# A change to a kernel

A Trainium2 kernel in raw Bass. Each change is traced through the code before it is run; then its result is given, and at the end why.

## The inputs

From the reference program:

~~~python
D_MODEL = 1024
BATCH = 1
SEQ = 256
DEPTH = 1
DEC_BATCH = 8
DEC_SEQ = 4
PAST_LEN = 256
PAGE_SIZE = 128
HEAD_DIM = 64
DSA_GROUPS = ((128, 1), (512, 4), (2048, 16))
DSA_HEADS = 4
DSA_BLOCK = 128
MOBA_HEADS = 4
MOBA_BLOCK = 256
MOBA_TOPK = 3
MOBA_Q_CHUNK = 64
ROT_DIM = HEAD_DIM // 4
ROPE_THETA = 500000.0
D_FF = -(-8 * D_MODEL // (3 * 256)) * 256
N_DSA_GROUPS = len(DSA_GROUPS)
DSA_WIDTH = N_DSA_GROUPS * DSA_HEADS * HEAD_DIM
DSA_OUT = DSA_HEADS * HEAD_DIM
MOBA_WIDTH = MOBA_HEADS * HEAD_DIM
W_IN_SPLITS = [DSA_WIDTH, 2 * DSA_WIDTH, 3 * DSA_WIDTH, 3 * DSA_WIDTH + MOBA_WIDTH,
               3 * DSA_WIDTH + 2 * MOBA_WIDTH, 3 * DSA_WIDTH + 3 * MOBA_WIDTH,
               3 * DSA_WIDTH + 3 * MOBA_WIDTH + D_MODEL]
W_IN_COLS = 3 * DSA_WIDTH + 3 * MOBA_WIDTH + 2 * D_MODEL
LN_EPS = 1e-5
ALPHA = (2 * DEPTH) ** 0.25
BETA = (8 * DEPTH) ** -0.25
kernel_name = "dilated_moba_gated_deepnorm_decoder_step"
_drawn_inputs = setup_inputs
def setup_inputs(seed: int = 0) -> dict:
    key = jax.random.key(seed)
    ks = jax.random.split(key, 24)
    f32 = jnp.float32
    nrm = lambda k, shape, s: jax.random.normal(k, shape, f32) * s
    n_pages = PAST_LEN // PAGE_SIZE
    n_used = DEC_BATCH * n_pages
    n_phys = n_used + max(1, n_used // 4)
    page_table = jax.random.permutation(ks[0], n_phys)[:n_used].reshape(DEC_BATCH, n_pages).astype(jnp.int32)
    lw = [min(w, PAST_LEN) for w, _ in DSA_GROUPS]
    return {
        'x_prompt': nrm(ks[1], (BATCH, SEQ, D_MODEL), 1.0),
        'x_sample': nrm(ks[2], (DEC_BATCH, DEC_SEQ, D_MODEL), 1.0),
        'cache_kv_a0': nrm(ks[3], (DEPTH, DEC_BATCH, lw[0], 2, DSA_HEADS, HEAD_DIM), 1.0),
        'cache_kv_a1': nrm(ks[4], (DEPTH, DEC_BATCH, lw[1], 2, DSA_HEADS, HEAD_DIM), 1.0),
        'cache_kv_a2': nrm(ks[5], (DEPTH, DEC_BATCH, lw[2], 2, DSA_HEADS, HEAD_DIM), 1.0),
        'cache_kv_b': nrm(ks[6], (DEPTH, n_phys, PAGE_SIZE, 2, MOBA_HEADS, HEAD_DIM), 1.0),
        'page_table': page_table,
        'c_prompt': nrm(ks[7], (BATCH, D_MODEL), 1.0),
        'c_sample': nrm(ks[8], (DEC_BATCH, D_MODEL), 1.0),
        'w_ada': nrm(ks[9], (DEPTH, D_MODEL, 6 * D_MODEL), 0.5 * D_MODEL ** -0.5),
        'b_ada': nrm(ks[10], (DEPTH, 6 * D_MODEL), 0.02),
        'w_in': nrm(ks[11], (DEPTH, D_MODEL, W_IN_COLS), D_MODEL ** -0.5),
        'w_pa': nrm(ks[12], (DEPTH, DSA_OUT, D_MODEL), DSA_OUT ** -0.5),
        'w_pb': nrm(ks[13], (DEPTH, MOBA_WIDTH, D_MODEL), MOBA_WIDTH ** -0.5),
        'w_o': nrm(ks[14], (DEPTH, D_MODEL, D_MODEL), BETA * D_MODEL ** -0.5),
        'ln1_g': 1.0 + nrm(ks[15], (DEPTH, D_MODEL), 0.02),
        'ln1_b': nrm(ks[16], (DEPTH, D_MODEL), 0.02),
        'w_up': nrm(ks[17], (DEPTH, D_MODEL, 2 * D_FF), D_MODEL ** -0.5),
        'w_down': nrm(ks[18], (DEPTH, D_FF, D_MODEL), BETA * D_FF ** -0.5),
        'ln2_g': 1.0 + nrm(ks[19], (DEPTH, D_MODEL), 0.02),
        'ln2_b': nrm(ks[20], (DEPTH, D_MODEL), 0.02),
    }
def setup_inputs(seed=0):
    import zlib
    import numpy as np
    out = dict(_drawn_inputs(seed))
    spreads = {}
    factors = {'cache_kv_b': 6.395, 'ln1_g': 7.707, 'ln1_b': 7.771, 'ln2_g': 8.014, 'ln2_b': 8.339}
    for name, (base, spread) in spreads.items():
        noise = np.random.default_rng([zlib.crc32(name.encode()), seed]).standard_normal(out[name].shape)
        drawn = base * np.exp(spread * noise) if base else spread * noise
        out[name] = __import__('jax').numpy.asarray(drawn.astype(out[name].dtype))
    for name, factor in factors.items():
        out[name] = (out[name] * factor).astype(out[name].dtype)
    return out
~~~

## The kernel

This version passes the check below. Parts that the changes do not touch are left out, as marked.

~~~python
import math
from contextlib import ExitStack
import concourse.bass as bass
from concourse import mybir
from concourse.alu_op_type import AluOpType as ALU
F32 = mybir.dt.float32
F32R = mybir.dt.float32r
ACT = mybir.ActivationFunctionType
D = 1024
KT = D // 128
PROMPT = 256
DEC_B, DEC_T = 8, 4
SAMPLE = DEC_B * DEC_T
TOK = PROMPT + SAMPLE
# ... lines 15 to 17 left out
E = 64
ROT = E // 4
THETA = 500000.0
D_FF = -(-8 * D // (3 * 256)) * 256
# ... lines 22 to 29 left out
RAW = 3
SPLIT = 4
N_ADA0 = 8
MIX0 = N_ADA0
GATE0 = MIX0 + 24
# ... lines 35 to 38 left out
UP0 = ADA2 + 2
# ... lines 40 to 67 left out
    b, _, t = row_of(np.arange(128))
# ... lines 69 to 83 left out
C_MS = 256 + 2 * TOK
# ... lines 85 to 90 left out
C_SEL = C_SELM + 8
C_END = C_SEL + SAMPLE
def constants():
# ... lines 94 to 98 left out
    c[:, C_MS:C_MS + 832] = sample_mask()
# ... lines 100 to 104 left out
    c[:, C_EPS] = EPS
    b, h, t = row_of(np.arange(128))
    c[:, C_SELM:C_SELM + 8] = (b // 4 * 4 + h)[:, None] == np.arange(8)[None, :]
# ... lines 108 to 118 stand in the diff
    return t[:, bass.ds(blk, 1), :].rearrange("p a t -> p (a t)")
class Count:
    def __init__(self, sem):
        self.sem, self.n = sem, 0
# ... lines 123 to 125 left out
def q_blk(g, hp):
    return 2 * g + hp if g < 3 else 18 + hp
def k_blk(g, hp):
    return 6 + 2 * g + hp if g < 3 else 20 + hp
# ... lines 130 to 133 left out
UNITS = [(0, t, (h,)) for t in (1, 0) for h in range(4)] + [(1, t, (h, h + 1)) for t in (1, 0) for h in (0, 2)]
N_UNITS = len(UNITS)
def rows_before(u):
    return sum(len(heads) for _, _, heads in UNITS[:u])
def keys_of(u):
    br, t, _ = UNITS[u]
# ... lines 140 to 142 left out
def build(nc, x_prompt, x_sample, cache_a, cache_rows, cache_b, page_table, c_prompt, c_sample, w_ada, b_ada, w_in,
# ... lines 144 to 147 left out
    at = [(base + 63) // 64 * 64]
    def sb(name, shape, dt=F32, offset=None):
        size = 4
        for n in shape[1:]:
            size *= n
        if offset is None:
            offset = at[0]
            at[0] += (size + 31) // 32 * 32
        return nc.alloc_sbuf_tensor_at(name, list(shape), dt, offset=offset), offset
    xT, _ = sb("xT", [128, KT, TOK])
    act_hi, _ = sb("act_hi", [128, KT, TOK], F32R)
    act_lo, _ = sb("act_lo", [128, KT, TOK], F32R)
    raw, _ = sb("raw", [128, RAW, 2048])
    w_hi, _ = sb("w_hi", [128, SPLIT, 1024], F32R)
    w_lo, _ = sb("w_lo", [128, SPLIT, 1024], F32R)
# ... lines 163 to 173 stand in the diff
    c_hl, _ = sb("c_hl", [128, KT, 18], F32R)
    small, _ = sb("small", [128, 128])
    rows, _ = sb("rows", [64, 128])
    pages, _ = sb("pages", [1, DEC_B * N_PAGES], mybir.dt.int32)
    x_tok, _ = sb("x_tok", [128, 3, D], F32, o_tok)
# ... lines 179 to 184 stand in the diff
    oT_hi, _ = sb("oT_hi", [128, 4, TOK], F32R, o_kT)
    oT_lo, _ = sb("oT_lo", [128, 4, TOK], F32R, o_qz)
    assert 4 * TOK <= 2 * 832 and 4 * TOK <= 4 * 2 * 4 * 48
    f_hi, _ = sb("f_hi", [128, FT, TOK], F32R, o_qkvg)
    f_lo, _ = sb("f_lo", [128, FT, TOK], F32R, o_qkvg + FT * TOK * 4)
    assert o_qkvg + 2 * FT * TOK * 4 <= o_tok
    ln_rows, _ = sb("ln_rows", [128, 2, D], F32, o_tok)
    y_tok, _ = sb("y_tok", [128, 3, D], F32, o_tok + 2 * D * 4)
    silu_t, _ = sb("silu_t", [128, 2, TOK], F32, o_tmp)
    f_t, _ = sb("f_t", [128, 2, TOK], F32, o_tmp + 2 * TOK * 4)
    rstd, _ = sb("rstd", [128, TOK], F32, o_tmp + 4 * TOK * 4)
    h_t, _ = sb("h_t", [128, 2, TOK], F32, o_tmp + 5 * TOK * 4)
    k_early, _ = sb("k_early", [128, 6, 256], F32, o_qkvg + 24 * TOK * 4)
    k_late, _ = sb("k_late", [128, 6, 256], F32, o_tmp + 3 * 768 * 4)
    v_more, _ = sb("v_more", [128, 6, 256], F32, o_kT)
    o_masked, _ = sb("o_masked", [128, 2, 512], F32, o_qkvg + 8 * TOK * 4)
    gated, _ = sb("gated", [128, 4, TOK], F32, o_tmp)
    shift, _ = sb("shift", [128, TOK], F32, o_tmp)
    off_mean, _ = sb("off_mean", [128, TOK], F32, o_tmp + TOK * 4)
    off_sq, _ = sb("off_sq", [128, TOK], F32, o_tmp + 2 * TOK * 4)
    h2_t, _ = sb("h2_t", [128, KT, TOK], F32, o_qkvg + 16 * TOK * 4)
    rope_t, _ = sb("rope_t", [128, 2, TOK], F32, o_tmp)
    ctok, _ = sb("ctok", [9, D], F32, o_tmp)
    c_t, _ = sb("c_t", [128, KT, 9], F32, o_tmp + 8 * TOK * 4)
    lnp, _ = sb("lnp", [128, 80])
    st6, _ = sb("st6", [128, 3, 4, 6])
    ident = cst[:, C_ID:C_ID + 128]
    ones = cst[:, C_ONE:C_ONE + 128]
    assert at[0] <= nc.sbuf_usable_end
    psum = nc.alloc_psum_tensor("psum", [128, 8, 512], F32)
    def sem(name):
        return nc.alloc_semaphore(name)
    const_in, x_in, c_in, rows_in, pages_in = sem("const_in"), sem("x_in"), sem("c_in"), sem("rows_in"), sem("pages_in")
    ln_rows_in = sem("ln_rows_in")
# ... lines 219 to 225 stand in the diff
    c_silu, c_hi, c_ready = sem("c_silu"), sem("c_hi"), sem("c_ready")
    x_ready_act, x_ready_dve = sem("x_ready_act"), sem("x_ready_dve")
# ... lines 228 to 232 left out
    qz_zero, qz_ready = sem("qz_zero"), sem("qz_ready")
    tok_turned, v_tok, k_tok = sem("tok_turned"), sem("v_tok"), sem("k_tok")
    kt_turned, kt_x, kt_y, scored_s = sem("kt_turned"), sem("kt_x"), sem("kt_y"), sem("scored_s")
    max_s, exp_s, prob_s = sem("max_s"), sem("exp_s"), sem("prob_s")
    probT_turned, probT_s, pv_s = sem("probT_turned"), sem("probT_s"), sem("pv_s")
# ... lines 238 to 252 left out
    masks_in, new_keys = sem("masks_in"), sem("new_keys")
# ... lines 254 to 265 left out
    MIX_TRIPS = 4
# ... lines 267 to 277 left out
    def raw_half(n_static_slot, hh, by_rows):
        if by_rows:
# ... lines 280 to 292 stand in the diff
        return t[:, slot, :].rearrange("p (k n) -> p k n", k=8)
    def split_hi(act, nb, slot4, rslot, hh, need, by_rows=False):
        act.wait_ge(raw_in[rslot], need)
        if not isinstance(nb, int) or nb >= SPLIT:
            act.wait_ge(half_used, nb - SPLIT + 1)
        nc.scalar.activation(part(w_hi, slot4, by_rows), raw_half(rslot, hh, by_rows), ACT.Copy).then_inc(hi_ready, 1)
# ... lines 299 to 312 left out
    def hi_static(act, nb):
        if nb in ALL:
            _, s, r, hh, by, need = ALL[nb]
            split_hi(act, nb, s, r, hh, need, by)
    def lo_static(dve, nb):
        if nb in ALL:
            _, s, r, hh, by, need = ALL[nb]
            split_lo(dve, nb, s, r, hh, by)
    PAB_BANK = (0, 1, 6, 3)
    SHIFT_BLOCKS = 2
# ... lines 323 to 328 left out
    def _(sp):
        sp.dma_start(cst[:, 0:C_COS], const[:, 0:C_COS]).then_inc(const_in, 16)
        sp.dma_start(ctok[0:1, :], c_prompt).then_inc(c_in, 16)
        sp.dma_start(ctok[1:9, :], c_sample).then_inc(c_in, 16)
        def load(n, slot, src, dst, first_use):
            if not first_use:
                sp.wait_ge(lo_ready, halves_of(n - RAW + 1))
            sp.dma_start(dst, src).then_inc(raw_in[slot], 16)
        for n in range(MIX0):
# ... lines 338 to 344 left out
            if n == 3:
                sp.dma_start(x_tok[:, 0:2, :], x_prompt.rearrange("a (t p) d -> p (a t) d", p=128)).then_inc(x_in, 16)
                sp.dma_start(x_tok[0:SAMPLE, 2, :], x_sample.rearrange("b t d -> (b t) d")).then_inc(x_in, 16)
        load(MIX0, MIX0 % RAW, w_in_v[:, :, 0:256], raw8(MIX0 % RAW), False)
        sp.dma_start(cst[:, C_COS:C_MS], const[:, C_COS:C_MS]).then_inc(tables_in, 16)
        def mix_loads(i):
            for k in range(6):
                col = sp.snap((i * 3 + (k // 2 if k % 2 == 0 else N_ADA0 + k // 2)) * 256)
                sp.wait_ge(lo_ready, i * 12 + 2 * (MIX0 + k - RAW + 1))
                sp.sem_inc(sp_past, 1)
                src = (w_in_v if k % 2 == 0 else w_ada_v)[:, :, bass.ds(col, 256)]
                sp.dma_start(raw8((MIX0 + k) % RAW), src).then_inc(raw_in[(MIX0 + k) % RAW], 16)
        def mix_load_first(k):
            n, col = MIX0 + k, 256 * (k // 2 if k % 2 == 0 else N_ADA0 + k // 2)
# ... lines 359 to 376 stand in the diff
                load(n, n % RAW, w_in_v[:, :, col:col + 256], raw8(n % RAW), False)
            elif n < PAB0:
                j = 20 + n - ADA1
                load(n, n % RAW, w_ada_v[:, :, 256 * j:256 * j + 256], raw8(n % RAW), False)
            elif n < WO0:
                j = n - PAB0
                dst = raw[:, n % RAW, :].rearrange("p (k n) -> p k n", k=4)
                load(n, n % RAW, w_pa_v[:, :, 512 * j:512 * j + 512], dst[:, 0:2, :], False)
                sp.dma_start(dst[:, 2:4, :], w_pb_v[:, :, 512 * j:512 * j + 512]).then_inc(raw_in[n % RAW], 16)
            elif n < ADA2:
                j = n - WO0
                load(n, n % RAW, w_o_v[:, :, 256 * j:256 * j + 256], raw8(n % RAW), False)
            else:
# ... lines 390 to 418 stand in the diff
                n = UP0 + k
                col = sp.snap((i * 3 + k // 2) * 256 + (D_FF if k % 2 == 0 else 0))
                sp.wait_ge(lo_ready, i * 12 + 2 * (n - RAW + 1))
                sp.sem_inc(sp_past, 1)
                sp.dma_start(raw8(n % RAW), w_up_v[:, :, bass.ds(col, 256)]).then_inc(raw_in[n % RAW], 16)
        for n in range(UP0 + 6 * UP_TRIPS, DOWN0):
            k = n - UP0
            col = (k // 2) * 256 + (D_FF if k % 2 == 0 else 0)
            load(n, n % RAW, w_up_v[:, :, col:col + 256], raw8(n % RAW), False)
        for n in range(DOWN0, DOWN0 + 12):
            c, hcol = (n - DOWN0) % 6, (n - DOWN0) // 6
            nk = min(4, FT - 4 * c)
            dst = raw[:, n % RAW, 0:512 * nk].rearrange("p (k n) -> p k n", k=nk)
            load(n, n % RAW, w_down_v[:, 4 * c:4 * c + nk, 512 * hcol:512 * hcol + 512], dst, False)
        def store_prompt(t, c0, done):
            sp.wait_ge(done, t + 1)
            sp.dma_start(y_prompt[0, 128 * t:128 * t + 128, c0:c0 + 512], y_tok[:, t, c0:c0 + 512]).then_inc(y_stored, 16)
        store_prompt(0, 512, y_done)
        store_prompt(0, 0, y_done_pool)
        store_prompt(1, 512, y_done)
        sp.wait_ge(y_done, 3)
# ... lines 440 to 446 stand in the diff
        nc.tensor.matmul(out, hi_l, lo_r, start=False, stop=False, skip_group_check=True)
        return nc.tensor.matmul(out, lo_l, hi_r, start=False, stop=stop, skip_group_check=True)
    def unit_mm(pe, nb, slot, bank, rhs_ready=None, before=0):
        pe.wait_ge(lo_ready, nb + 1)
        wh, wl = part(w_hi, slot, False), part(w_lo, slot, False)
        for k in range(KT):
            if rhs_ready is not None:
                pe.wait_ge(rhs_ready, before + k + 1)
            mm = mm3(psum[:, bank, 0:TOK], wh[:, k, :], wl[:, k, :], act_hi[:, k, :], act_lo[:, k, :], k == 0, k == KT - 1)
        mm.then_inc(half_used, 1)
    def ada_mm(pe, nb, slot, bank, hh):
# ... lines 458 to 460 left out
        for k in range(KT):
            nc.tensor.matmul(out, c_hl[:, k, :], wh[:, k, :], start=(k == 0), stop=False, skip_group_check=True)
            mm = nc.tensor.matmul(out, c_hl[:, k, :], wl[:, k, :], start=False, stop=(k == KT - 1), skip_group_check=True)
        mm.then_inc(half_used, 1)
    def ada_turn(pe, a, bank, slot):
        pe.wait_ge(ada_row, a + 1)
        pe.sem_inc(pe_past, 1)
        for hh in range(2):
            mm = nc.tensor.transpose(psum[:, bank, 256 + 18 * hh:256 + 18 * hh + 18],
                                     rowbuf[:, slot, 128 * hh:128 * hh + 128], cst[0:18, 0:18])
        mm.then_inc(ada_turned, 1)
# ... lines 472 to 474 left out
    def _(pe):
# ... lines 476 to 527 left out
        for j in range(8):
            g, hp = j // 2, j % 2
            if j == 1:
                pe.wait_ge(acc_free[0], 12)
                pe.wait_ge(acc_free[1], 12)
            for kind in range(2):
                bank = 2 * (1 - j % 2) + kind
                if kind == 0:
                    pe.wait_ge(acc_free[hp], v_blk(g, hp) // 2 + 1)
                    if j >= 2:
                        pe.wait_ge(v_tok, j - 1)
                else:
                    pe.wait_ge(roped, k_blk(g, hp) + 1 if g < 3 else 15 + hp)
                    if j >= 2:
                        pe.wait_ge(k_tok, j - 1)
                blk = (v_blk if kind == 0 else k_blk)(g, hp)
                for t in range(2):
                    nc.tensor.transpose(psum[:, bank, 128 * t:128 * t + 128], qkvg[:, blk, 128 * t:128 * t + 128], ident)
                nc.tensor.transpose(psum[0:SAMPLE, bank, 256:384], qkvg[:, blk, PROMPT:TOK], ident).then_inc(tok_turned, 1)
            if j == 1:
                ada_turn(pe, N_ADA0 + 11, 5 + (N_ADA0 + 11) % 3, (N_ADA0 + 11) % 3)
# ... lines 549 to 587 stand in the diff
                mm = nc.tensor.transpose(psum[0:nc_, 4 + n // 4, 128 * (n % 4):128 * (n % 4) + 128],
# ... lines 589 to 609 stand in the diff
            if u >= 1:
                pe.wait_ge(maxed, rows_before(u))
            nk = 128 * (t + 1)
            for i, h in enumerate(heads):
                p0, c0 = E * (h % 2), 512 * i
                for g in ((0, 1, 2) if br == 0 else (3,)):
                    mm = nc.tensor.matmul(psum[:, 2 + c0 // 512, c0 % 512:c0 % 512 + nk],
                                          qkvg[p0:p0 + E, q_blk(g, h // 2), 128 * t:128 * t + 128],
                                          qkvg[p0:p0 + E, k_blk(g, h // 2), 0:nk], start=True, stop=True,
                                          skip_group_check=True)
                    c0 += nk
            mm.then_inc(scored, 1)
        def prompt_turn(u):
# ... lines 623 to 628 left out
            for n in range(cols_of(u) // 128):
                mm = nc.tensor.transpose(psum[:, 4 + n // 4, 128 * (n % 4):128 * (n % 4) + 128],
                                         prb[:, u % 2, 128 * n:128 * n + 128], ident)
            mm.then_inc(turned, 1)
        def prompt_values(u):
            br, t, heads = UNITS[u]
# ... lines 635 to 639 left out
            for i, h in enumerate(heads):
                for g in groups:
                    for kb in range(t + 1):
                        mm = nc.tensor.matmul(psum[:, 6, E * i:E * i + E], prbT[:, u % 2, 128 * n:128 * n + 128],
                                              tok[:, kb, 1, 256 * g + E * h:256 * g + E * h + E],
                                              start=(g == groups[0] and kb == 0), stop=(g == groups[-1] and kb == t),
                                              skip_group_check=True)
                        n += 1
            mm.then_inc(pv_done, 1)
        def outputs_turn(br):
            for f in range(2):
                for t in range(2):
                    mm = nc.tensor.transpose(psum[:, 3 - br, 256 * f + 128 * t:256 * f + 128 * t + 128],
                                             o_tokens[:, t, br, 128 * f:128 * f + 128], ident)
# ... lines 654 to 661 stand in the diff
                prompt_scores(s - 2)
            if 3 <= s < N_UNITS + 3:
# ... lines 664 to 673 stand in the diff
                outputs_turn(0)
        pe.wait_ge(masked_s, 2)
        for f in range(4):
            for half in range(2):
                mm = nc.tensor.matmul(psum[:, 7, SAMPLE * f:SAMPLE * f + SAMPLE], o_masked[:, half, 128 * f:128 * f + 128],
                                      cst[:, C_SEL:C_SEL + SAMPLE], start=(f == 0 and half == 0), stop=(half == 1),
                                      skip_group_check=True)
        mm.then_inc(sel_done, 1)
        def ada_static(a, chunk, bank):
# ... lines 683 to 690 left out
        for h in range(4):
# ... lines 692 to 698 left out
            for m in range(4):
                n = 4 * h + m
                if n < 2:
                    pe.wait_ge(acc_free[n], 20)
# ... lines 703 to 800 left out
    def _(act):
# ... lines 802 to 824 left out
        for k in range(KT):
# ... lines 826 to 828 left out
            nc.scalar.activation(act_hi[:, k, :], qkvg[:, k, :], ACT.Copy).then_inc(h_hi, 1)
        hi_static(act, 2 * MIX0 + 3)
        def mix(i, kinds, last=False):
            for k in range(6):
                nb0 = i * 12 + 2 * (MIX0 + k)
                for hh in range(2):
                    nb = nb0 + hh
                    if k % 2 == 0 and kinds[k // 2]:
                        act.wait_ge(half_used, nb + 1)
                        blk = i * 6 + (k + hh)
                        nc.scalar.activation(block_at(qkvg, blk), psum[:, hh, 0:TOK], ACT.Copy).then_inc(evicted, 1)
# ... lines 840 to 844 left out
                    if not (last and k == 5):
                        split_hi(act, nb + AHEAD, (2 * k + hh) % SPLIT, rslot, hh, (i * 2 + ((MIX0 + kk) // RAW + 1)) * 16)
        with act.Fori(0, 2) as i:
# ... lines 848 to 850 left out
        for j in range(8):
            act.wait_ge(tok_turned, 2 * j + 1)
            bank = 2 * (1 - j % 2)
            nc.scalar.activation(tok[:, 0:2, 1, 128 * j:128 * j + 128],
# ... lines 855 to 869 stand in the diff
                                 accum_out=small[:, 6 + br:7 + br]).then_inc(exp_s, 1)
        def softmax_exp(u):
# ... lines 872 to 880 left out
        def prbT_copy(u):
# ... lines 882 to 885 left out
            nc.scalar.activation(prbT[:, u % 2, 0:n], psum[:, 4, 0:n], ACT.Copy).then_inc(prbT_a, 1)
        def sigmoids(c0, c1):
            nc.scalar.activation(qkvg[:, c0:c1, :], qkvg[:, c0:c1, :], ACT.Sigmoid).then_inc(gate_ready, 1)
        for s in range(16):
            if s >= 14:
                act.wait_ge(acc_free[s % 2], (24 + s) // 2)
            act.wait_ge(half_used, 2 * GATE0 + s + 1)
            if s == 8:
                act.wait_ge(tok_turned, 16)
            nc.scalar.activation(qkvg[:, gate_slot(s), :], psum[:, s % 2, 0:TOK], ACT.Copy).then_inc(acc_free[s % 2], 1)
# ... lines 896 to 1022 left out
    def _(dve):
        V = nc.vector
# ... lines 1025 to 1122 left out
        for j in range(8):
            dve.wait_ge(tok_turned, 2 * j + 2)
            bank = 3 - 2 * (j % 2)
            V.tensor_copy(tok[:, 0:2, 0, 128 * j:128 * j + 128], psum[:, bank, 0:256].rearrange("p (t c) -> p t c", t=2))
            V.tensor_copy(tok[0:SAMPLE, 2, 0, 128 * j:128 * j + 128], psum[0:SAMPLE, bank, 256:384]).then_inc(k_tok, 1)
# ... lines 1128 to 1130 left out
        dve.wait_ge(qz_zero, 1)
        for g in range(4):
            for hp in range(2):
                for h2 in range(2):
                    dst = qz[E * h2:E * h2 + E, g, hp, :, :].rearrange("p q (s c) -> p q s c", c=16)
                    dst = dst[:, :, 0:3:2, 8 * hp + 4 * h2:8 * hp + 4 * h2 + 4]
                    src = qkvg[E * h2:E * h2 + E, q_blk(g, hp), PROMPT:TOK].rearrange("p (s q t) -> p q s t", s=2, t=4)
# ... lines 1138 to 1159 stand in the diff
            link(ins)
        link(V.tensor_tensor(small[:, 1:2], small[:, 0:1], small[:, 1:2], ALU.max))
        V.tensor_scalar(small[:, 4:5], small[:, 1:2], -SCALE, None, ALU.mult).then_inc(max_s, 1)
        V.tensor_scalar(small[:, 5:6], small[:, 2:3], -SCALE, None, ALU.mult).then_inc(max_s, 1)
        def softmax_max(u):
            br, t, heads = UNITS[u]
# ... lines 1166 to 1171 left out
            for i in range(len(heads)):
                r = rows_before(u) + i
                src = psum[:, 2:4, :].rearrange("p b c -> p (b c)")[:, 512 * i:512 * i + n]
# ... lines 1175 to 1184 left out
        def out_copy(u):
            br, t, heads = UNITS[u]
            r0, r1 = rows_before(u), rows_before(u + 1)
            dve.wait_ge(exped, r1)
            link(V.reciprocal(small[:, 96 + r0:96 + r1], small[:, 32 + r0:32 + r1]))
            dve.wait_ge(pv_done, u + 1)
            for i, h in enumerate(heads):
                ins = V.tensor_scalar(o_tokens[:, t, br, E * h:E * h + E], psum[:, 6, E * i:E * i + E],
# ... lines 1193 to 1199 stand in the diff
            for br in range(2):
                ins = V.tensor_tensor(o_masked[:, half, 256 * br:256 * br + 256].rearrange("p (j e) -> p j e", e=E),
                                      psum[:, 7, 256 * br:256 * br + 256].rearrange("p (j e) -> p j e", e=E), pick, ALU.mult)
            ins.then_inc(masked_s, 1)
        def oT_rest(br):
            dve.wait_ge(oT_h, 1 if br == 0 else 3)
            V.tensor_tensor(oT_lo[:, 2 * br:2 * br + 2, 0:PROMPT], psum[:, 3 - br, :].rearrange("p (k c) -> p k c", c=PROMPT),
                            oT_hi[:, 2 * br:2 * br + 2, 0:PROMPT].bitcast(F32), ALU.subtract).then_inc(oT_l, 1)
        for s in range(16):
            lo_static(dve, 2 * GATE0 + s + AHEAD)
            if s == 1:
                dve.wait_ge(exp_s, 2)
                link(V.reciprocal(small[:, 10:12], small[:, 6:8]))
                for br, (c0, c1) in enumerate(((0, 544), (544, 832))):
                    V.tensor_scalar(s_prb[:, c0:c1], s_prb[:, c0:c1], small[:, 10 + br:11 + br], None, ALU.mult).then_inc(prob_s, 1)
# ... lines 1215 to 1226 left out
        V.tensor_tensor(oT_lo[:, :, PROMPT:TOK], psum[:, 7, 0:4 * SAMPLE].rearrange("p (k c) -> p k c", c=SAMPLE),
                        oT_hi[:, :, PROMPT:TOK].bitcast(F32), ALU.subtract).then_inc(oT_l, 1)
# ... lines 1229 to 1379 left out
        def biased(t, c0, scaled):
            nt = 128 if t < 2 else SAMPLE
            dve.wait_ge(y_scaled, scaled)
            V.scalar_tensor_tensor(y_tok[0:nt, t, c0:D], y_tok[0:nt, t, c0:D], small[0:nt, 63 + t:64 + t],
                                   ln_rows[0:nt, 1, c0:D], ALU.mult, ALU.add).then_inc(y_done, 1)
# ... lines 1385 to 1389 left out
        biased(1, 512, 2)
        biased(2, 0, 4)
# ... lines 1392 to 1397 stand in the diff
        pool.wait_ge(tables_in, 16)
        with pool.Fori(0, 12) as i:
            cos_mult(i, i)
# ... lines 1401 to 1424 stand in the diff
        pool.wait_ge(shift_ready, 1)
        for m in SHIFT_ORDER:
# ... lines 1427 to 1448 left out
        nc.gpsimd.tensor_tensor(hs4, hs4, by_batch(3), ALU.add).then_inc(h2s_ready, 1)
        centre(6)
# ... lines 1451 to 1457 stand in the diff
            pool.wait_ge(half_used, b * 5 + 2 * UP0)
            for g in range(3):
                pool.dma_start(kv_sample[g][bass.ds(b, 1), 0:BUF[g] - DEC_T, :],
                               cache_rows[g][bass.ds(b, 1), DEC_T:BUF[g], :]).then_inc(moved, 16)
# ... lines 1462 to 1474 left out
def kernel(**inputs):
# ... lines 1476 to 1485 left out
    const = nc.dram_tensor("in_const", (128, C_END), F32, kind="ExternalInput").ap()
# ... lines 1487 to 1499 left out
~~~

## The check

Each version is built for the chip and then run in the instruction-level simulator with its race detector on. The run must end, and the outputs must be finite and agree with the reference within bounds. A version can fail by a data race, a semaphore race, a deadlock, NaN or inf, wrong values, a read of memory that it has not written, or a refusal by the build. The simulator fills memory that was never written with NaN and refuses most reads of bytes that still belong to an earlier tile.

## Change 1, to the kernel above

~~~diff
--- before.py
+++ after.py
@@ -108,11 +108,13 @@
     c[:, C_SEL:C_SEL + SAMPLE] = (b * DEC_T + t)[:, None] == np.arange(SAMPLE)[None, :]
     return c
 S_PIECES = [(0, 128), (160, 128), (288, 128), (448, 64), (544, 128), (672, 128), (128, 32), (416, 32), (512, 32), (800, 32)]
-NEW_COL = [128, 416, 512, 800]
+KEY_COLS = [(0, 128, 2, 0), (128, 256, 2, 160), (384, 64, 3, 0), (448, 256, 3, 96)]
+NEW_AT = [(2, 128), (2, 416), (3, 64), (3, 352)]
+V_PLACE = [(0, 2), (1, 2), (4, 0), (5, 0), (6, 0), (0, 3), (1, 3), (4, 1)]
 SWAP = [(i + ROT // 2) % ROT if i < ROT else i for i in range(32)]
 KV_LOADS = 3 + N_PAGES
-KV_PLACES = 5
-N_POOL_STORES = 16
+KV_PLACES = 7
+N_POOL_STORES = 8
 def block_at(t, blk):
     if isinstance(blk, int):
         return t[:, blk, :]
@@ -163,11 +165,12 @@
     cst, _ = sb("cst", [128, C_END])
     qkvg, o_qkvg = sb("qkvg", [128, 32, TOK])
     kvin, _ = sb("kvin", [128, 2, 6, 256])
-    kT, o_kT = sb("kT", [128, 2, 832])
+    kT, o_kT = sb("kT", [128, 1664])
     qz, o_qz = sb("qz", [128, 4, 2, 4, 48])
     tok, o_tok = sb("tok", [128, 3, 2, 1024])
     tmp, o_tmp = sb("tmp", [128, 3840])
-    o_tokens, _ = sb("o_tokens", [128, 2, 2, 256])
+    o_tokens, o_otok = sb("o_tokens", [128, 2, 2, 256])
+    q_rows, _ = sb("q_rows", [128, 4, 2, 128], F32, o_otok)
     mod, _ = sb("mod", [128, 48, 9])
     rowbuf, _ = sb("rowbuf", [18, 3, 256])
     mod_t, _ = sb("mod_t", [128, 8, 9])
@@ -179,6 +182,10 @@
     s_msk, _ = sb("s_msk", [128, 832], F32, o_tmp)
     s_prb, _ = sb("s_prb", [128, 832], F32, o_tmp + 832 * 4)
     s_prbT, _ = sb("s_prbT", [128, 10, 128], F32, o_qz)
+    kc_a, _ = sb("kc_a", [128, 2, 704], F32, o_kT)
+    kc_b, _ = sb("kc_b", [128, 2, 704], F32, o_tmp)
+    newk, _ = sb("newk", [128, 2, 4, SAMPLE], F32, o_kT + 2 * 704 * 4)
+    assert 2 * 704 + 2 * 4 * SAMPLE <= 1664
     msk, _ = sb("msk", [128, 768], F32, o_tmp)
     prb, _ = sb("prb", [128, 2, 768], F32, o_tmp + 768 * 4)
     prbT, _ = sb("prbT", [128, 2, 768], F32, o_tmp + 3 * 768 * 4)
@@ -219,7 +226,7 @@
     raw_in = [sem(f"raw_in{i}") for i in range(RAW)]
     kv_in = [sem(f"kv_in{i}") for i in range(KV_PLACES)]
     tables_in, moved, masked_s, sel_done = (sem(n) for n in ("tables_in", "moved", "masked_s", "sel_done"))
-    stored, y_stored = sem("stored"), sem("y_stored")
+    stored_k, stored_v, y_stored = sem("stored_k"), sem("stored_v"), sem("y_stored")
     hi_ready, lo_ready, half_used = sem("hi_ready"), sem("lo_ready"), sem("half_used")
     acc_free = [sem("acc_free0"), sem("acc_free1")]
     turned_c, turned_rows, turned_x = sem("turned_c"), sem("turned_rows"), sem("turned_x")
@@ -280,13 +287,19 @@
             return raw[:, n_static_slot, 1024 * hh:1024 * hh + 1024]
         return raw8(n_static_slot)[:, :, 128 * hh:128 * hh + 128]
     def kv_place(b, kind):
-        if kind == 0:
-            return b % 4, b // 4
-        place = (0, 1, 4)[b % 3]
-        return place, b // 3 + (2 if place < 2 else 0)
-    def kv_tile(b, kind):
+        return (b % 4, b // 4) if kind == 0 else V_PLACE[b]
+    def kv_tiles(b, kind, tile, n=1):
         place, _ = kv_place(b, kind)
-        return kvin[:, place, :, :] if place < 2 else (k_early, k_late, v_more)[place - 2]
+        if place < 5:
+            t = kvin[:, place, :, :] if place < 2 else (k_early, k_late, v_more)[place - 2]
+            return t[:, tile:tile + n, :]
+        if tile < 4:
+            keys = tok[:, 2 * (place - 5), 0, :]
+        else:
+            keys, tile = tok[:, 1, 0, :], tile - 4 + 2 * (place - 5)
+        return keys[:, 256 * tile:256 * (tile + n)].rearrange("p (n c) -> p n c", n=n)
+    def keys_at(q):
+        return (kc_a if q < 2 else kc_b)[:, q % 2, :]
     def part(t, slot, by_rows):
         if by_rows:
             return t[:, slot, :]
@@ -359,18 +372,18 @@
             load(n, n % RAW, (w_in_v if k % 2 == 0 else w_ada_v)[:, :, col:col + 256], raw8(n % RAW), False)
         for k in range(1, 6):
             mix_load_first(k)
-        with sp.Fori(1, MIX_TRIPS) as i:
+        with sp.Fori(1, MIX_TRIPS - 1) as i:
             mix_loads(i)
-        sp.dma_start(cst[:, C_MS:C_END], const[:, C_MS:C_END]).then_inc(masks_in, 16)
         def load_kv(b, kind):
-            dst, s = kv_tile(b, kind), kv_in[kv_place(b, kind)[0]]
-            sp.dma_start(dst[:, 0, :], cache_a[0][b, :, kind, :]).then_inc(s, 16)
-            sp.dma_start(dst[:, 1:3, :], cache_a[1][b, :, kind, :].rearrange("(n p) c -> p n c", p=128)).then_inc(s, 16)
+            s = kv_in[kv_place(b, kind)[0]]
+            sp.dma_start(kv_tiles(b, kind, 0)[:, 0, :], cache_a[0][b, :, kind, :]).then_inc(s, 16)
+            sp.dma_start(kv_tiles(b, kind, 1, 2), cache_a[1][b, :, kind, :].rearrange("(n p) c -> p n c", p=128)).then_inc(s, 16)
             src = cache_a[2][b, :, kind, :].rearrange("(g r) c -> g r c", r=16)[:, 0:4, :]
-            sp.dma_start(dst[0:64, 5, :], src).then_inc(s, 16)
+            sp.dma_start(kv_tiles(b, kind, 5)[0:64, 0, :], src).then_inc(s, 16)
             for j in range(N_PAGES):
                 page = sp.value_load(pages[0:1, N_PAGES * b + j:N_PAGES * b + j + 1], min_val=0, max_val=cache_b.shape[0] - 1)
-                sp.dma_start(dst[:, 3 + j, :], cache_b[bass.ds(page, 1), :, kind, :].rearrange("a p c -> (a p) c")).then_inc(s, 16)
+                sp.dma_start(kv_tiles(b, kind, 3 + j)[:, 0, :],
+                             cache_b[bass.ds(page, 1), :, kind, :].rearrange("a p c -> (a p) c")).then_inc(s, 16)
         def load_static(n):
             if n < ADA1:
                 col = 3072 + 256 * (n - GATE0)
@@ -390,29 +403,35 @@
                 j = 22 + n - ADA2
                 load(n, n % RAW, w_ada_v[:, :, 256 * j:256 * j + 256], raw8(n % RAW), False)
         sp.wait_ge(pages_in, 16)
+        sp.dma_start(cst[:, C_MS:C_END], const[:, C_MS:C_END]).then_inc(masks_in, 16)
+        for b in range(4):
+            load_kv(b, 0)
+        with sp.Fori(MIX_TRIPS - 1, MIX_TRIPS) as i:
+            mix_loads(i)
         load_static(GATE0)
-        for b in range(3):
-            load_kv(b, 0)
         load_static(GATE0 + 1)
-        for b in range(3, DEC_B):
-            if b >= 4:
-                sp.wait_ge(kt_turned, 2 * (b - 4) + 2)
+        for b in range(4, DEC_B):
+            sp.wait_ge(kt_turned, b + 1)
             load_kv(b, 0)
         load_static(GATE0 + 2)
         for b in range(2):
-            sp.wait_ge(kt_turned, 2 * (4 + b) + 2)
+            sp.wait_ge(kt_turned, 13 + b)
             load_kv(b, 1)
         load_static(GATE0 + 3)
+        sp.wait_ge(scored_s, 4)
+        load_kv(2, 1)
         load_static(GATE0 + 4)
+        sp.wait_ge(stored_k, 16 * N_POOL_STORES)
+        load_kv(3, 1)
         load_static(GATE0 + 5)
-        sp.wait_ge(scored_s, 2 * DEC_B)
-        load_kv(2, 1)
+        load_kv(4, 1)
         load_static(GATE0 + 6)
-        for b in range(3, DEC_B):
-            sp.wait_ge(pv_s, b - 2)
-            load_kv(b, 1)
-            load_static(GATE0 + 4 + b)
-        for n in range(GATE0 + 4 + DEC_B, UP0):
+        sp.wait_ge(pv_s, 1)
+        load_kv(5, 1)
+        load_static(GATE0 + 7)
+        load_kv(6, 1)
+        load_kv(7, 1)
+        for n in range(GATE0 + 8, UP0):
             load_static(n)
         with sp.Fori(0, UP_TRIPS) as i:
             for k in range(6):
@@ -440,7 +459,8 @@
         sp.dma_start(y_sample.rearrange("b t d -> (b t) d"), y_tok[0:SAMPLE, 2, :]).then_inc(y_stored, 16)
         store_prompt(1, 0, y_done_pool)
         sp.wait_ge(y_stored, 16 * 5)
-        sp.wait_ge(stored, 16 * N_POOL_STORES)
+        sp.wait_ge(stored_k, 16 * N_POOL_STORES)
+        sp.wait_ge(stored_v, 16 * N_POOL_STORES)
         sp.wait_ge(moved, 16 * 3 * DEC_B)
     def mm3(out, hi_l, lo_l, hi_r, lo_r, start, stop):
         nc.tensor.matmul(out, hi_l, hi_r, start=start, stop=False, skip_group_check=True)
@@ -549,39 +569,53 @@
         pe.wait_ge(ada_mod, N_ADA0 + 12)
         pe.wait_ge(v_tok, 8)
         pe.wait_ge(k_tok, 8)
-        def keys_turn(idx):
-            b, hp = idx // 2, idx % 2
+        def keys_turn(i):
+            half, hp, q = i // 8, i // 4 % 2, i % 4
+            b = 4 * half + q
             if hp == 0:
                 place, before = kv_place(b, 0)
                 pe.wait_ge(kv_in[place], 16 * KV_LOADS * (before + 1))
-            if idx >= 2:
-                pe.wait_ge(kt_x, idx - 1)
-                pe.wait_ge(kt_y, idx - 1)
+            if i >= 2:
+                pe.wait_ge(kt_x, i - 1)
+                pe.wait_ge(kt_y, i - 1)
             for n, (tile, nr, _) in enumerate(kv_pieces()):
-                bank = 4 + 2 * hp + (n >= 3)
+                bank = 4 + 2 * (q % 2) + (n >= 3)
                 col = 128 * n if n < 3 else (0, 64, 192)[n - 3]
-                mm = nc.tensor.transpose(psum[:, bank, col:col + nr], kv_tile(b, 0)[0:nr, tile, 128 * hp:128 * hp + 128],
+                mm = nc.tensor.transpose(psum[:, bank, col:col + nr], kv_tiles(b, 0, tile)[0:nr, 0, 128 * hp:128 * hp + 128],
                                          cst[0:nr, 0:nr])
             mm.then_inc(kt_turned, 1)
-        def sample_scores(idx):
-            b, hp = idx // 2, idx % 2
-            pe.wait_ge(kt_x, idx + 1)
-            pe.wait_ge(kt_y, idx + 1)
-            r0, half = 32 * (b % 4), b // 4
-            if idx == 0:
+        def sample_scores(quad):
+            half, hp = quad // 2, quad % 2
+            pe.wait_ge(kt_x, 4 * quad + 4)
+            pe.wait_ge(kt_y, 4 * quad + 4)
+            if quad == 0:
                 pe.wait_ge(qz_ready, 1)
-                pe.wait_ge(new_keys, 8)
-            for g, (c0, n, bank, o0) in enumerate(((0, 160, 2, 0), (160, 288, 2, 160), (448, 96, 3, 0), (544, 288, 3, 96))):
-                w = qz[:, g, hp, b % 4, 16 * half:16 * half + 32]
-                mm = nc.tensor.matmul(psum[r0:r0 + 32, bank, o0:o0 + n], w, kT[:, hp, c0:c0 + n],
-                                      start=(half == 0 and hp == 0 and g in (0, 2)), stop=(half == 1 and hp == 1),
-                                      skip_group_check=True)
+            for g, (c0, n, bank, o0) in enumerate(KEY_COLS):
+                for q in range(4):
+                    mm = nc.tensor.matmul(psum[32 * q:32 * q + 32, bank, o0:o0 + n], qz[:, g, hp, q, 16 * half:16 * half + 32],
+                                          keys_at(q)[:, c0:c0 + n], start=(quad == 0 and g in (0, 2)), stop=(quad == 3),
+                                          skip_group_check=True)
             mm.then_inc(scored_s, 1)
-        for idx in range(2 * DEC_B + 1):
-            if idx < 2 * DEC_B:
-                keys_turn(idx)
-            if idx >= 1:
-                sample_scores(idx - 1)
+        def new_scores():
+            pe.wait_ge(new_keys, 24)
+            for g, (bank, o0) in enumerate(NEW_AT):
+                for hp in range(2):
+                    nc.tensor.matmul(psum[:, bank, o0:o0 + SAMPLE], q_rows[:, g, hp, :], newk[:, hp, g, :], start=False, stop=(hp == 1),
+                                     skip_group_check=True)
+        for i in range(6):
+            keys_turn(i)
+        sample_scores(0)
+        keys_turn(6)
+        keys_turn(7)
+        unit_mm(pe, 2 * GATE0, 0, 0)
+        sample_scores(1)
+        for i in range(8, 14):
+            keys_turn(i)
+        sample_scores(2)
+        keys_turn(14)
+        keys_turn(15)
+        new_scores()
+        sample_scores(3)
         def sample_probs_turn():
             pe.wait_ge(prob_s, 2)
             for n, (c0, nc_) in enumerate(S_PIECES):
@@ -589,21 +623,21 @@
                                          s_prb[:, c0:c0 + nc_], ident)
                 if n in (3, 7, 9):
                     mm.then_inc(probT_turned, 1)
-        def sample_values(b):
-            q, half = b % 4, b // 4
-            if q == 0:
-                if half == 1:
-                    pe.wait_ge(masked_s, 1)
-                for g in range(4):
-                    nc.tensor.matmul(psum[:, 7, 256 * (g // 3):256 * (g // 3) + 256], s_prbT[0:SAMPLE, 6 + g, :],
-                                     tok[0:SAMPLE, 2, 1, 256 * g:256 * g + 256], start=(g == 0), stop=False,
-                                     skip_group_check=True)
-            place, before = kv_place(b, 1)
-            pe.wait_ge(kv_in[place], 16 * KV_LOADS * (before + 1))
+        def sample_values(half):
+            if half == 1:
+                pe.wait_ge(masked_s, 1)
+            for g in range(4):
+                nc.tensor.matmul(psum[:, 7, 256 * (g // 3):256 * (g // 3) + 256], s_prbT[0:SAMPLE, 6 + g, :],
+                                 tok[0:SAMPLE, 2, 1, 256 * g:256 * g + 256], start=(g == 0), stop=False,
+                                 skip_group_check=True)
+            for q in range(4):
+                place, before = kv_place(4 * half + q, 1)
+                pe.wait_ge(kv_in[place], 16 * KV_LOADS * (before + 1))
             for n, (tile, nr, br) in enumerate(((0, 128, 0), (1, 128, 0), (2, 128, 0), (5, 64, 0), (3, 128, 1), (4, 128, 1))):
-                mm = nc.tensor.matmul(psum[32 * q:32 * q + 32, 7, 256 * br:256 * br + 256],
-                                      s_prbT[0:nr, n, 32 * q:32 * q + 32], kv_tile(b, 1)[0:nr, tile, :],
-                                      start=False, stop=(q == 3), skip_group_check=True)
+                for q in range(4):
+                    mm = nc.tensor.matmul(psum[32 * q:32 * q + 32, 7, 256 * br:256 * br + 256],
+                                          s_prbT[0:nr, n, 32 * q:32 * q + 32], kv_tiles(4 * half + q, 1, tile)[0:nr, 0, :],
+                                          start=False, stop=(n == 5), skip_group_check=True)
             mm.then_inc(pv_s, 1)
         def prompt_scores(u):
             br, t, heads = UNITS[u]
@@ -654,8 +688,9 @@
             mm.then_inc(oT_turned, 1)
         for s in range(16):
             u = 24 + s
-            pe.wait_ge(acc_free[s % 2], u // 2)
-            unit_mm(pe, 2 * GATE0 + s, s % SPLIT, s % 2)
+            if s >= 1:
+                pe.wait_ge(acc_free[s % 2], u // 2)
+                unit_mm(pe, 2 * GATE0 + s, s % SPLIT, s % 2)
             if s == 2:
                 sample_probs_turn()
             if 2 <= s < N_UNITS + 2:
@@ -664,10 +699,8 @@
                 prompt_turn(s - 3)
             if 4 <= s < N_UNITS + 4:
                 prompt_values(s - 4)
-            if 5 <= s < 9:
-                sample_values(s - 5)
-            if 10 <= s < 14:
-                sample_values(s - 6)
+            if s in (8, 13):
+                sample_values(s // 13)
             if s == 14:
                 pe.wait_ge(o_ready, 8)
                 pe.wait_ge(maxed, 16)
@@ -855,15 +888,13 @@
                                  psum[:, bank, 0:256].rearrange("p (t c) -> p t c", t=2), ACT.Copy)
             nc.scalar.activation(tok[0:SAMPLE, 2, 1, 128 * j:128 * j + 128], psum[0:SAMPLE, bank, 256:384],
                                  ACT.Copy).then_inc(v_tok, 1)
-        for idx in range(2 * DEC_B):
-            b, hp = idx // 2, idx % 2
-            act.wait_ge(kt_turned, idx + 1)
-            if idx >= 2:
-                act.wait_ge(scored_s, idx - 1)
-            nc.scalar.activation(kT[:, hp, 0:128], psum[:, 4 + 2 * hp, 0:128], ACT.Copy)
-            nc.scalar.activation(kT[:, hp, 160:416], psum[:, 4 + 2 * hp, 128:384], ACT.Copy).then_inc(kt_x, 1)
-            if idx in (10, 12):
-                hi_static(act, 2 * GATE0 + idx // 2 - 3)
+        for i in range(16):
+            act.wait_ge(kt_turned, i + 1)
+            if i >= 4:
+                act.wait_ge(scored_s, i // 4)
+            nc.scalar.activation(keys_at(i % 4)[:, 0:384], psum[:, 4 + 2 * (i % 2), 0:384], ACT.Copy).then_inc(kt_x, 1)
+            if i in (5, 7):
+                hi_static(act, 2 * GATE0 + i // 2)
         for br, (c0, c1) in enumerate(((0, 544), (544, 832))):
             act.wait_ge(max_s, br + 1)
             nc.scalar.activation(s_prb[:, c0:c1], s_msk[:, c0:c1], ACT.Exp, bias=small[:, 4 + br:5 + br], scale=SCALE,
@@ -1138,22 +1169,20 @@
                     ins = V.tensor_copy(dst, src)
         ins.then_inc(qz_ready, 1)
         dve.wait_ge(masks_in, 16)
-        for idx in range(2 * DEC_B):
-            b, hp = idx // 2, idx % 2
-            dve.wait_ge(kt_turned, idx + 1)
-            if idx >= 2:
-                dve.wait_ge(scored_s, idx - 1)
-            V.tensor_copy(kT[:, hp, 448:512], psum[:, 5 + 2 * hp, 0:64])
-            V.tensor_copy(kT[:, hp, 544:800], psum[:, 5 + 2 * hp, 64:320]).then_inc(kt_y, 1)
-            if idx in (10, 12):
-                lo_static(dve, 2 * GATE0 + idx // 2 - 3)
-            if idx == 6:
+        for i in range(16):
+            dve.wait_ge(kt_turned, i + 1)
+            if i >= 4:
+                dve.wait_ge(scored_s, i // 4)
+            V.tensor_copy(keys_at(i % 4)[:, 384:704], psum[:, 5 + 2 * (i % 2), 0:320]).then_inc(kt_y, 1)
+            if i in (5, 7):
+                lo_static(dve, 2 * GATE0 + i // 2)
+            if i == 9:
                 add_bias(16, 40, N_ADA0 + 12)
                 gain, bias = (lnp[:, c:c + 8].unsqueeze(2).broadcast_to([128, 8, 9]) for c in (48, 56))
                 link(V.tensor_tensor(mod_t[:, :, :], mod[:, 32:40, :], bias, ALU.mult))
                 link(V.tensor_tensor(mod[:, 24:32, :], mod[:, 24:32, :], mod_t[:, :, :], ALU.add))
                 link(V.tensor_tensor(mod[:, 32:40, :], mod[:, 32:40, :], gain, ALU.mult))
-        dve.wait_ge(scored_s, 2 * DEC_B)
+        dve.wait_ge(scored_s, 4)
         for j, (c0, c1, bank, o0) in enumerate(((0, 448, 2, 0), (448, 544, 3, 0), (544, 832, 3, 96))):
             ins = V.tensor_tensor_reduce(s_msk[:, c0:c1], psum[:, bank, o0:o0 + c1 - c0], cst[:, C_MS + c0:C_MS + c1],
                                          1.0, -3.0e38, ALU.add, ALU.max, small[:, j:j + 1])
@@ -1193,7 +1222,7 @@
                                       small[:, 96 + r0 + i:97 + r0 + i], None, ALU.mult)
             ins.then_inc(o_ready, 1)
         def own_rows(half):
-            dve.wait_ge(pv_s, 4 * half + 4)
+            dve.wait_ge(pv_s, half + 1)
             if half == 0:
                 dve.wait_ge(scored, 8)
             pick = cst[:, C_SELM + 4 * half:C_SELM + 4 * half + 4].unsqueeze(2).broadcast_to([128, 4, E])
@@ -1392,6 +1421,7 @@
     @block.gpsimd
     def _(pool):
         nc.gpsimd.memset(qz[:], 0.0).then_inc(qz_zero, 1)
+        nc.gpsimd.memset(o_tokens[:], 0.0).then_inc(qz_zero, 1)
         def cos_mult(blk, ru):
             pool.wait_ge(evicted, ru + 1)
             nc.gpsimd.tensor_tensor(block_at(qkvg, blk), block_at(qkvg, blk), cst[:, C_COS:C_COS + TOK], ALU.mult).then_inc(cos_done, 1)
@@ -1401,24 +1431,25 @@
         for blk in range(18, 22):
             cos_mult(blk, blk - 6)
         pool.wait_ge(roped, 16)
+        pool.wait_ge(qz_zero, 2)
         for g in range(4):
             for hp in range(2):
-                nc.gpsimd.tensor_copy(kT[:, hp, NEW_COL[g]:NEW_COL[g] + SAMPLE], qkvg[:, k_blk(g, hp), PROMPT:TOK]).then_inc(new_keys, 1)
+                nc.gpsimd.tensor_copy(newk[:, hp, g, :], qkvg[:, k_blk(g, hp), PROMPT:TOK]).then_inc(new_keys, 1)
+                for h2 in range(2):
+                    dst = q_rows[E * h2:E * h2 + E, g, hp, :].rearrange("p (q s c) -> p q s c", s=2, c=16)
+                    src = qkvg[E * h2:E * h2 + E, q_blk(g, hp), PROMPT:TOK].rearrange("p (s q t) -> p q s t", s=2, t=4)
+                    nc.gpsimd.tensor_copy(dst[:, :, :, 8 * hp + 4 * h2:8 * hp + 4 * h2 + 4], src).then_inc(new_keys, 1)
         nc.gpsimd.tensor_scalar(xT[:], xT[:], ALPHA, None, ALU.mult).then_inc(x_scaled, 1)
-        pool.wait_ge(scored_s, 2 * DEC_B)
-        pool.wait_ge(k_tok, 8)
-        pool.wait_ge(v_tok, 8)
-        for kind in range(2):
+        for kind, turned_to, done in ((0, k_tok, stored_k), (1, v_tok, stored_v)):
+            pool.wait_ge(turned_to, 8)
             for g in range(4):
                 lo = PROMPT - (min(WIN[g], PROMPT) if g < 3 else PROMPT)
                 cols = slice(256 * g, 256 * g + 256)
                 dst = kv_prompt[g].rearrange("(t p) s c -> p t s c", p=128)
-                pool.dma_start(dst[:, :, kind, :], tok[:, lo // 128:2, kind, cols]).then_inc(stored, 16)
-        for kind in range(2):
-            for g in range(4):
+                pool.dma_start(dst[:, :, kind, :], tok[:, lo // 128:2, kind, cols]).then_inc(done, 16)
                 dst = kv_sample[g][:, (BUF[g] - DEC_T if g < 3 else 0):, 256 * kind:256 * kind + 256]
                 src = tok[0:SAMPLE, 2, kind, 256 * g:256 * g + 256]
-                pool.dma_start(dst, src).then_inc(stored, 16)
+                pool.dma_start(dst, src).then_inc(done, 16)
         for m in range(KT):
             pool.wait_ge(gated_ready, 8 * (m // 4) + 4 + m % 4 + 1)
             nc.gpsimd.tensor_tensor(qkvg[:, m, :], qkvg[:, m, :], gated[:, m % 4, :], ALU.add).then_inc(merged, 1)
@@ -1451,7 +1482,8 @@
         pool.wait_ge(centred, 2)
         pool.wait_ge(h2_ready, KT)
         nc.gpsimd.tensor_tensor(xT[:], xT[:], rstd[:].unsqueeze(1).broadcast_to([128, KT, TOK]), ALU.mult).then_inc(x1_scaled, 1)
-        pool.wait_ge(stored, 16 * N_POOL_STORES)
+        pool.wait_ge(stored_k, 16 * N_POOL_STORES)
+        pool.wait_ge(stored_v, 16 * N_POOL_STORES)
         pool.dma_start(ln_rows[:, 0, :], ln2_g.broadcast_to([128, D])).then_inc(ln_rows_in, 16)
         pool.dma_start(ln_rows[:, 1, :], ln2_b.broadcast_to([128, D])).then_inc(ln_rows_in, 16)
         with pool.Fori(0, DEC_B) as b:
~~~

### Trace

1. Hunks in order.
- Constants: `KEY_COLS`, `NEW_AT`, `V_PLACE`; `KV_PLACES` 7, `N_POOL_STORES` 8.
- `kT` flattened; `q_rows` laid over `o_tokens`.
- `kc_a` and `newk` over `kT`, `kc_b` over `tmp`.
- `stored` split into `stored_k`, `stored_v`.
- `kv_tiles`: places 5 and 6 inside `tok[:, :, 0, :]`; `keys_at`.
- SP: mix loop shortened, loads through `kv_tiles`.
- SP order: K0..3 before the last mix trip; new waits on `kt_turned`, `scored_s`, `stored_k`, `pv_s`.
- SP tail waits on both store semaphores.
- PE: `keys_turn`, `sample_scores` by quad, `new_scores`, early `unit_mm` into bank 0.
- PE: `sample_values(half)`, bank 7.
- PE gate loop skips unit s=0; values at s=8, 13.
- ACT and DVE key copies from banks 4..7; DVE waits `scored_s` 4.
- `own_rows` waits `pv_s` half+1.
- Pool: memset of `o_tokens`; `newk` and `q_rows` copies; stores regrouped; later waits.

2. Reuse of key places. `keys_turn(i)`: i=0..3 is hp 0 of batches 0..3, i=4..7 is hp 1. Batch 0 is last read at i=4, giving `kt_turned` 5, and SP waits `b + 1` = 5 for b=4; b=7 waits 8 (i=7). Batch 4 is last read at i=12, giving 13, and V0 waits `13 + b` = 13; V1 waits 14. The counts match.

3. `kv_in` counts. Place 0 receives K0, K4, V0, V5, so V5 has before=3, as `V_PLACE[5]` = (0, 3) says; place 1 likewise. Place 4 receives V2 and V7: (4,0), (4,1). V5..V7 follow `sp.wait_ge(pv_s, 1)`, which comes after PE's waits on the earlier sets. No wait can be filled by a later set.

4. Places 5 and 6. Place 5 tiles 0..3 are `tok[:,0,0,:]`, tiles 4,5 are `tok[:,1,0,0:512]`. Place 6 takes `tok[:,2,0,:]` and `tok[:,1,0,512:1024]`. They are disjoint. The printed readers of kind 0 are 4 prompt and 4 sample stores on `stored_k`: 8 × 16 = 128, the value SP awaits before V3. `prompt_values` reads kind 1 only. Closed by that wait.

5. `v_more` (floats 0..1536 of `kT`) covers `kc_a` (0..1408) and part of `newk` (1408..1664). V2 waits `scored_s` 4. `new_scores` carries no increment but precedes `sample_scores(3)`, and the Trainium skill, "TensorE: Matmul & The Clock Gate", states that matmuls end in program order. The load is ordered behind both.

6. Key copies. PE's bank `4 + 2*(q % 2)` equals the readers' `4 + 2*(i % 2)`; reuse waits `kt_x`, `kt_y` i−1. `keys_at(i % 4)` is rewritten after `scored_s` i//4. By hand: turn 5 needs `kt_x` 4 (copies 0..3, no score wait). Turn 6 needs 5; copy 4 needs `scored_s` 1, issued just before. Turn 10 needs 9; copy 8 needs 2, issued. Turn 13 needs 12. Turn 14 needs 13; copy 12 needs 3, issued. `hi_static` 66 and 67 need load GATE0+1, which SP issues before K4, and `half_used` 63 and 64, both from the mix. No cycle appears.

7. `kc_b` spans floats 0..1408 of `tmp`. `rope_t` lies there, and PE has waited `roped` 16 (j=7) before any `kt_turned`. `s_msk` is written after `scored_s` 4 and `s_prb` after `max_s`. Whether other early users of `k_early` or `k_late` bytes end before the earlier K2, K3 loads lies in lines left out.

8. Early `unit_mm` into bank 0 lacks its `acc_free` wait. PE already passed `acc_free[0]` 12 at j==1. The last token turn in bank 0 (j=7, kind 0) is released by `pe.wait_ge(v_tok, 8)`. Both old uses are finished.

9. Score accumulation. Quad 0 starts bank 2 at g=0 and bank 3 at g=2, once per quadrant q. Columns: bank 2 holds 0:128, new 128:160, 160:416, new 416:448; bank 3 holds 0:64, new 64:96, 96:352, new 352:384. DVE reads 0:448, 0:96, 96:384. The Trainium skill, "PSUM — Partial Sum Buffer", says a matmul without `first_mm` overwrites where the bit is clear, so hp 0 of `new_scores` overwrites and hp 1 adds. Key columns 384:448 and 448:704 come from bank 5 or 7, columns 0:64 and 64:320, agreeing with `KEY_COLS`.

10. Rows of `q_rows`. `(q s c)` gives row 32q+16s+c. In `qz`, half 0 takes columns 0:32 with its batch in rows 0:16, and half 1 takes 16:48 with its batch in rows 16:32. The layouts agree. `new_keys` totals 8 × 3 = 24, the value awaited. All Pool operands are in SBUF.

11. Who writes `q_rows` before `new_scores` reads it? The matmul reads `q_rows[:, g, hp, :]`, 128 partitions × 128 columns. The copies write, for each (g, hp) and each 64-partition half, `[:, :, :, 8*hp+4*h2 : +4]`: 4 × 2 × 4 = 32 of 128 columns. The other 96 columns must be zero, and their only writer is `nc.gpsimd.memset(o_tokens[:], 0.0)`. Address and size coincide (1024 floats each) and `pool.wait_ge(qz_zero, 2)` gives the order, but the write is under the name `o_tokens`. By contrast `qz` is zeroed as `qz[:]`, and `kc_a`, `kc_b` and `newk` are written under their own names over every column read. Three quarters of the stationary operand still belong to `o_tokens` at the first matmul (g=0, hp=0), and the check refuses a read of bytes that belong to an earlier tile.

12. `qz_zero` now has two increments while DVE waits for 1. Both come from Pool. The Trainium skill, "GPSIMD Engine Reference", says each core begins an instruction after finishing its share of the previous one, and completion needs all eight cores. The first increment is therefore the `qz` memset. A detector could still object, but the order holds.

13. Later waits. `pv_s` 1 arrives at PE s=8, which needs unit 72 (load GATE0+4) and V0..V3; all precede `sp.wait_ge(pv_s, 1)`. DVE's split for s=8, with AHEAD apparently 4, needs GATE0+6, also issued before it. The removed `pool.wait_ge(scored_s, 16)` guarded stores whose sources are covered by `k_tok` and `v_tok` 8. DVE's `o_tokens` writes follow `pv_done`, after `new_scores`. Where PE waits `probT_s` is in lines left out.

14. Weighing. Counts, banks and layouts close, and no cycle was found. The read in step 11 happens on every schedule and ranks first. The two-source wait on `qz_zero` and the unseen users of the early K places are only possible faults. The forecast is a refused read of `q_rows` bytes still held by `o_tokens`, at the first matmul of `new_scores`. The version would pass if the simulator tracks these aliased raw tensors by address alone.

Verdict before the run: it reads memory that it has not written, or goes out of bounds (chance of passing: 30 in 100).

### Result

The version failed with a data race.

~~~text
RaceCondition: Serialization hazard (Pool instruction with Q7 core 4 reading SBUF partitions 64-79 then Pool instruction with Q7 core 0 reading SBUF partitions 64-79): the earlier instruction is Pool instruction #35 and engine Pool is only synchronized with Pool instructions through #34 when the current instruction issues; two Q7 cores both reading, or both writing, the same 16 SBUF partitions at the same time can corrupt data and hang the Pool engine (seen on trn2 hardware). Make the Pool engine wait for the earlier instruction's completion before it issues the current one.
Earlier instruction:
I-7346 :  PL TensorCopy wait:S[qz_zero]>=2 out=[dt.float32@newk_77_set:[[256, 128], [1, 32]]] in=[dt.float32@qkvg_56_set+1984:[[9216, 128], [1, 32]]]  update:S[new_keys]++1
Current instruction:
I-7348 :  PL TensorCopy out=[dt.float32@q_rows_63_set+65540:[[1024, 64], [16, 8], [1, 4]]] in=[dt.float32@qkvg_56_set+590080:[[9216, 64], [4, 4], [16, 2], [1, 4]]]  update:S[new_keys]++1
~~~

## Why change 1 failed

Another version passed the same check. Against the failing version:

~~~diff
--- before.py
+++ after.py
@@ -1421,7 +1421,7 @@
     @block.gpsimd
     def _(pool):
         nc.gpsimd.memset(qz[:], 0.0).then_inc(qz_zero, 1)
-        nc.gpsimd.memset(o_tokens[:], 0.0).then_inc(qz_zero, 1)
+        nc.gpsimd.memset(q_rows[:], 0.0).then_inc(qz_zero, 1)
         def cos_mult(blk, ru):
             pool.wait_ge(evicted, ru + 1)
             nc.gpsimd.tensor_tensor(block_at(qkvg, blk), block_at(qkvg, blk), cst[:, C_COS:C_COS + TOK], ALU.mult).then_inc(cos_done, 1)
@@ -1435,10 +1435,14 @@
         for g in range(4):
             for hp in range(2):
                 nc.gpsimd.tensor_copy(newk[:, hp, g, :], qkvg[:, k_blk(g, hp), PROMPT:TOK]).then_inc(new_keys, 1)
-                for h2 in range(2):
+        for h2 in range(2):
+            pool.wait_ge(new_keys, 8 * h2 + 8)
+            for g in range(4):
+                for hp in range(2):
                     dst = q_rows[E * h2:E * h2 + E, g, hp, :].rearrange("p (q s c) -> p q s c", s=2, c=16)
                     src = qkvg[E * h2:E * h2 + E, q_blk(g, hp), PROMPT:TOK].rearrange("p (s q t) -> p q s t", s=2, t=4)
                     nc.gpsimd.tensor_copy(dst[:, :, :, 8 * hp + 4 * h2:8 * hp + 4 * h2 + 4], src).then_inc(new_keys, 1)
+        pool.wait_ge(new_keys, 24)
         nc.gpsimd.tensor_scalar(xT[:], xT[:], ALPHA, None, ALU.mult).then_inc(x_scaled, 1)
         for kind, turned_to, done in ((0, k_tok, stored_k), (1, v_tok, stored_v)):
             pool.wait_ge(turned_to, 8)
~~~

The two instructions are Pool copies of the trip g=0, hp=0. I-7346 is the `newk[:, hp, g, :]` copy over 128 partitions (offset 1984 = 6×288+256, `k_blk(0,0)`). I-7348 is the h2=1 copy into `q_rows` (590080 = 64×9216+256: 64 partitions from partition 64).

The deciding rule comes from the message: two Q7 cores may not both read, or both write, the same 16 partitions at once. Core 4 reads partitions 64-79 in the first copy and core 0 in the second, with no wait between them. The Trainium skill, "GPSIMD Engine Reference", agrees that consecutive Pool instructions are no barrier between cores. The passing kernel's Pool key copies all spanned 128 partitions, so no partition changed core.

The repair regroups the copies and adds `pool.wait_ge(new_keys, 8 * h2 + 8)`, so the h2=1 copies start after 16 completions; `pool.wait_ge(new_keys, 24)` protects the following 128-partition `xT` instruction. These completion waits cure the overlap. By the message, the overlap can corrupt data and hang the Pool engine, as seen on trn2 hardware.

The trace's main suspicion is also gone: the passing version zeroes `q_rows[:]` by name. Whether `memset(o_tokens[:])` would be refused is not run.

The trace in hindsight. Step 10 dismissed the new Pool copies with "All Pool operands are in SBUF." It assumed legal operands were enough and never set each copy beside its Pool neighbours. The printed loop shows a 128-partition copy followed by `qkvg[E * h2:E * h2 + E, ...]`, starting at partition 64 for h2=1, with increments of `new_keys` but no Pool wait on it. Step 12 cited the page that says cores run ahead of each other, yet applied it only to `qz_zero`. That page's warning made the sequence worth flagging.

Step 14 said the read of step 11 "ranks first". That ranking is wrong: `new_scores` waits `new_keys` 24, so these copies are met earlier on every schedule. The step's closing condition, that the version would pass if aliased tensors are tracked "by address alone", is false too: the Pool hazard stands however those bytes are tracked. The two increments on `qz_zero` remain in the passing version and drew no objection there. The counts of steps 2, 3, 6 and 11 recount correctly.

To carry over. When a change places Pool instructions with different start partitions next to each other (all 128 partitions, then 64 from partition 64), check that Pool waits on the earlier one's completion semaphore before the later one, even where both only read those partitions.
